# A change to a kernel

A Trainium2 kernel in Tile. Each change is traced through the code before it is run; then its result is given, and at the end why.

## The inputs

From the reference program:

~~~python
D_MODEL = 4096
BATCH = 1
SEQ = 256
DEPTH = 1
N_META = 16
ATTN_HEADS = 16
HEAD_DIM = 128
D_ATTN = ATTN_HEADS * HEAD_DIM
D_CONV = D_MODEL - D_ATTN
CONV_GROUPS = 16
CONV_WIDTH = 3
D_MIX = D_ATTN + D_CONV
D_IN = 4 * D_ATTN + 4 * D_CONV
Q_BLOCK = 128
EPS = 1e-6
kernel_name = "hymba_stickbreak_shortconv_hybrid"
_drawn_inputs = setup_inputs
def setup_inputs(seed: int = 0) -> dict:
    key = jax.random.key(seed)
    ks = jax.random.split(key, 10)
    f32 = jnp.float32
    x = jax.random.normal(ks[0], (BATCH, SEQ, D_MODEL), f32)
    meta_tokens = jax.random.normal(ks[1], (N_META, D_MODEL), f32)
    norm_g = 1.0 + 0.01 * jax.random.normal(ks[2], (DEPTH, D_MODEL), f32)
    w_in = jax.random.normal(ks[3], (DEPTH, D_MODEL, D_IN), f32) * (D_MODEL ** -0.5)
    conv_w = jax.random.normal(ks[4], (DEPTH, CONV_WIDTH, D_CONV), f32) * (CONV_WIDTH ** -0.5)
    attn_norm_g = 1.0 + 0.01 * jax.random.normal(ks[5], (DEPTH, D_ATTN), f32)
    conv_norm_g = 1.0 + 0.01 * jax.random.normal(ks[6], (DEPTH, D_CONV), f32)
    w_out = jax.random.normal(ks[7], (DEPTH, D_MIX, D_MODEL), f32) * (D_MIX ** -0.5)
    final_norm_g = 1.0 + 0.01 * jax.random.normal(ks[8], (D_MODEL,), f32)
    return {"x": x, "meta_tokens": meta_tokens, "norm_g": norm_g, "w_in": w_in,
            "conv_w": conv_w, "attn_norm_g": attn_norm_g, "conv_norm_g": conv_norm_g,
            "w_out": w_out, "final_norm_g": final_norm_g}
def setup_inputs(seed=0):
    import zlib
    import numpy as np
    out = dict(_drawn_inputs(seed))
    spreads = {}
    factors = {'norm_g': 4.176, 'attn_norm_g': 8.0, 'conv_norm_g': 8.0, 'final_norm_g': 5.659}
    for name, (base, spread) in spreads.items():
        noise = np.random.default_rng([zlib.crc32(name.encode()), seed]).standard_normal(out[name].shape)
        drawn = base * np.exp(spread * noise) if base else spread * noise
        out[name] = __import__('jax').numpy.asarray(drawn.astype(out[name].dtype))
    for name, factor in factors.items():
        out[name] = (out[name] * factor).astype(out[name].dtype)
    return out
~~~

## The kernel

This version passes the check below.

~~~python
import math
from contextlib import ExitStack
import concourse.bass as bass
import concourse.tile as tile
from concourse import mybir
from concourse._compat import with_exitstack
F32 = mybir.dt.float32
F32R = mybir.dt.float32r
I32 = mybir.dt.int32
AF = mybir.ActivationFunctionType
ALU = mybir.AluOpType
AX = mybir.AxisListType
P = 128
D = 4096
KC = D // P
SEQ = 256
META = 16
L = SEQ + META
XROW = 320
HEADS = 16
UNITS = 32
UNITS_PER = 16
GROUPS = 8
EPS = 1e-6
ZW = 416
NEG = -1.0e30
SEED = float(0x5F1FFFF9)
NA = 2.38924456
NB = 0.703952253
RS = -0.375 * NB
WARM = 10
LOADS, SPLITS, RING = 7, 4, 6
HELD = (1, 4, 7, 10, 13)
LENT = (2, 0, 5, 3, 8, 6, 11, 9, 14, 12, 15)
SJ = (2, 0, 1, 5, 3, 4, 8, 6, 7, 11, 9, 10, 14, 12, 13, 15)
BARE = (10, 13)
OUT_ORDERS = (
    (0, 1, 2, 3, 4, 5, 6, 7, 8, 12, 9, 14, 10, 15, 11, 13),
    (0, 1, 2, 3, 8, 4, 9, 5, 10, 6, 11, 7, 12, 14, 13, 15),
    (0, 1, 8, 2, 9, 3, 10, 4, 11, 5, 12, 6, 13, 7, 14, 15),
    (0, 1, 8, 2, 9, 3, 10, 4, 11, 5, 12, 6, 13, 7, 14, 15),
)
OUT_SJ = (8, 9, 10, 11, 12, 13)
MIXED = {(0, "A"): 1, (1, "B"): 2, (3, "A"): 3, (6, "B"): 4, (7, "B"): 6, (10, "A"): 5}
def hwid(g):
    return 384 if g == GROUPS + 3 else 512
def sevens(g):
    return OUT_SJ[1:3] if g == GROUPS else OUT_SJ if g > GROUPS else SJ if g else ()
def seven(g, j):
    return j in sevens(g)
def in_pieces():
    out, zone = [], []
    def pair(g, j):
        for q in "ABTU" if seven(g, j) else "AB":
            out.append((q, g, j))
    def block(u, b, kcs):
        for kc in kcs:
            out.append(("p", (u, b), kc))
    def blocks_of(g, pairs):
        return [(2 * g + u, b, kcs) for u, b in pairs for kcs in ((0, 1), (2, 3))]
    first = ((0, 0), (0, 1), (0, 2), (0, 3), (1, 0), (1, 1), (1, 2))
    last = ((1, 3),)
    for g in range(GROUPS):
        if g:
            for t in blocks_of(g - 1, last):
                block(*t)
        else:
            for j in range(KC // 2):
                pair(g, j)
                if 4 <= j < 13:
                    out.append(("x", j - 4))
        zone += [("R", g)] * (len(out) - len(zone))
        todo = blocks_of(g, first)
        for c, j in enumerate(sevens(g)):
            pair(g, j)
            if c not in BARE:
                block(*todo.pop(0))
        for t in todo:
            block(*t)
        zone += [("S", g)] * (len(out) - len(zone))
    for i, t in enumerate(blocks_of(GROUPS - 1, last)):
        block(*t)
        if i:
            out.append(("m", 0))
    zone += [("Z", GROUPS - 1)] * (len(out) - len(zone))
    return out, zone
G0, CW0, AG0, CG0, NPAR = 0, 32, 80, 96, 112
@with_exitstack
def kernel_body(ctx, tc, xt, xin, xm, par, fg, w1, w2, out):
    nc = tc.nc
    const = ctx.enter_context(tc.tile_pool(name="const", bufs=1))
    wk = ctx.enter_context(tc.tile_pool(name="wk", bufs=1))
    wp = ctx.enter_context(tc.tile_pool(name="wp", bufs=4))
    wp.tile([P, 56], F32, name="pad_w", bufs=1)
    wk.tile([P, 46], F32, name="pad_wk")
    pp = ctx.enter_context(tc.tile_pool(name="pp", bufs=1, space=bass.MemoryType.PSUM))
    dp = ctx.enter_context(tc.tile_pool(name="dp", bufs=1, space=bass.MemoryType.DRAM))
    turn = [0]
    free = [[4, 5, 6, 7]]
    hd = {}
    def bank(nm, i=None):
        if i is None:
            i = free[0][turn[0] % len(free[0])]
            turn[0] += 1
        return pp.tile([P, 512], F32, tag=f"b{i}", name=nm)
    ones = wk.tile([P, P], F32, tag="zl0", name="ones")
    nc.vector.memset(ones, 1.0 / P)
    warm = bank("warm")
    for _ in range(WARM):
        nc.tensor.matmul(out=warm[:, :P], lhsT=ones, rhs=ones, start=True, stop=True)
    pt = const.tile([P, NPAR], F32, name="pt")
    nc.sync.dma_start(out=pt, in_=par)
    pieces, zone = in_pieces()
    ends, fin, top = {}, {}, {}
    for i, p in enumerate(pieces):
        if p[0] == "p":
            ends[p[1]] = i
        elif p[0] in "ABTU":
            top[p[1]] = i
        if p[0] == "p" and zone[i][0] == "S":
            fin[p[1][0] // 2] = i
    n1 = len(pieces)
    for g in range(GROUPS, GROUPS + 4):
        for at_, j in enumerate(OUT_ORDERS[g - GROUPS]):
            for q in "ABTU" if seven(g, j) else "AB":
                pieces.append((q, g, j))
                if g == GROUPS and (at_, q) in MIXED:
                    pieces.append(("m", MIXED[at_, q]))
                if g == GROUPS + 1 and (at_, q) == (4, "A"):
                    pieces.append(("k", 6))
        fin[g] = len(pieces) - 1
    for kc in range(8):
        pieces.append(("o", 8, kc))
    n = len(pieces)
    real = [i for i, p in enumerate(pieces) if p[0] in "ABTUpo"]
    nth = {i: sum(k < i for k in real) for i in range(n)}
    where, c1, c2 = {}, 0, 0
    for i, p in enumerate(pieces):
        if p[0] in "pAB" and i < n1:
            where[i] = w1[c1]
            c1 += 1
        elif p[0] in "ABo":
            where[i] = w2[c2]
            c2 += 1
    sumd = {j: dp.tile([P, 2, 4, P], F32, name=f"sumd{j}") for j in LENT}
    mixd = [dp.tile([P, 4, SEQ], F32, name=f"mixd{g}") for g in range(GROUPS - 1)]
    ident = const.tile([P, P], F32, name="ident")
    nc.vector.memset(ident, 0.0)
    nc.gpsimd.affine_select(out=ident, in_=ident, pattern=[[-1, P]], compare_op=ALU.not_equal, fill=1.0,
                            base=0, channel_multiplier=1)
    eight = const.tile([P, META], F32, name="eight")
    nc.vector.memset(eight, 1.0)
    nc.gpsimd.affine_select(out=eight, in_=eight, pattern=[[-8, META]], compare_op=ALU.is_ge, fill=0.0,
                            base=0, channel_multiplier=1)
    nc.gpsimd.affine_select(out=eight, in_=eight, pattern=[[8, META]], compare_op=ALU.is_ge, fill=0.0,
                            base=7, channel_multiplier=-1)
    at = const.tile([P, 4 * P], F32, name="at")
    nc.vector.memset(at[:, :P], 0.0)
    a3 = const.tile([META, P], F32, name="a3")
    nc.vector.memset(a3, 0.0)
    zmask = const.tile([P, L], F32, name="zmask")
    nc.vector.memset(zmask, 0.0)
    nc.gpsimd.affine_select(out=zmask[:, L - P:], in_=zmask[:, L - P:], pattern=[[-1, P]],
                            compare_op=ALU.is_gt, fill=NEG, base=0, channel_multiplier=1)
    half = const.tile([P, 1], F32, name="half")
    nc.vector.memset(half, 0.5)
    rstd = const.tile([P, L], F32, name="rstd")
    rstd2 = const.tile([P, SEQ + 2], F32, name="rstd2")
    rt = const.tile([P, 2], F32, name="rt")
    rq = const.tile([P, 2], F32, name="rq")
    rt2 = const.tile([P, 2], F32, name="rt2")
    fac = const.tile([P, 8], F32, name="fac")
    sq9 = const.tile([P, 9], F32, name="sq9")
    def rsqrt_raw(src, n, eps, x, y, t):
        v = nc.vector
        v.tensor_scalar(out=x, in0=src, scalar1=1.0 / n, scalar2=eps, op0=ALU.mult, op1=ALU.add)
        v.tensor_scalar(out=y.bitcast(I32), in0=x.bitcast(I32), scalar1=-0.5, scalar2=SEED,
                        op0=ALU.mult, op1=ALU.add)
        v.tensor_tensor(out=t, in0=y, in1=y, op=ALU.mult)
        v.tensor_tensor(out=t, in0=t, in1=x, op=ALU.mult)
        v.scalar_tensor_tensor(out=y, in0=t, scalar=-NA, in1=y, op0=ALU.add, op1=ALU.mult)
        v.scalar_tensor_tensor(out=t, in0=y, scalar=NB * NB, in1=y, op0=ALU.mult, op1=ALU.mult)
        v.tensor_tensor(out=t, in0=t, in1=x, op=ALU.mult)
        v.scalar_tensor_tensor(out=t, in0=t, scalar=-10.0 / 3.0, in1=t, op0=ALU.add, op1=ALU.mult)
        v.scalar_tensor_tensor(out=y, in0=t, scalar=5.0, in1=y, op0=ALU.add, op1=ALU.mult)
        return y
    def small(nm):
        return [wk.tile([P, 8], F32, tag=f"sm{i}", name=f"{nm}{i}") for i in range(3)]
    xctx = ExitStack()
    xp = xctx.enter_context(tc.tile_pool(name="xp", bufs=1, side="right"))
    xs = [xp.tile([P, 4, 2, XROW], F32R, name=f"xs{j}") for j in range(8)]
    xp.tile([P, 40], F32, name="pad_x")
    sctx = ExitStack()
    sp = sctx.enter_context(tc.tile_pool(name="sp", bufs=1))
    S = {j: sp.tile([P, 2, 4, P], F32R, name=f"sum{j}") for j in HELD}
    xr = {}
    def load_x(j, parts=1):
        t = wk.tile([P, 2, L], F32, tag="cb0" if j % 2 else "cq", name=f"xr{j}")
        for i in range(parts):
            c = slice(2 * i // parts, 2 * (i + 1) // parts)
            nc.sync.dma_start(out=t[:, c, :], in_=xt[:, 2 * j + c.start:2 * j + c.stop, :])
        xr[j] = t
    def prep_x(j, parts=1):
        t = xr.pop(j)
        x = xs[j // 2][:, 2 * (j % 2):2 * (j % 2) + 2, :, :L]
        for i in range(2):
            g = pt[:, G0 + 2 * j + i:G0 + 2 * j + i + 1]
            if i or parts == 2:
                nc.vector.tensor_scalar(out=t[:, i, :], in0=t[:, i, :], scalar1=g, scalar2=None, op0=ALU.mult)
            else:
                nc.scalar.mul(out=t[:, i, :], in_=t[:, i, :], mul=g)
            if parts == 2:
                nc.scalar.copy(out=x[:, i, 0, :], in_=t[:, i, :])
                nc.vector.tensor_tensor(out=x[:, i, 1, :], in0=t[:, i, :], in1=x[:, i, 0, :].bitcast(F32), op=ALU.subtract)
        if parts == 1:
            nc.scalar.copy(out=x[:, :, 0, :], in_=t)
            nc.vector.tensor_tensor(out=x[:, :, 1, :], in0=t, in1=x[:, :, 0, :].bitcast(F32), op=ALU.subtract)
        if j in HELD:
            token_sums(S[j], t[:, :, META:], j)
    def lent(j):
        return sp.tile([P, 2, 4, P], F32R, tag="lent", name=f"lent{j}", bufs=2)
    def late_sums(j):
        x = xs[j // 2][:, 2 * (j % 2):2 * (j % 2) + 2, :, META:L].bitcast(F32)
        t = wk.tile([P, 2, SEQ], F32, tag="cb1", name=f"xt{j}")
        nc.vector.tensor_tensor(out=t, in0=x[:, :, 0], in1=x[:, :, 1], op=ALU.add)
        d = lent(j)
        f = raw_sums(t, j)
        yield 3
        nc.scalar.copy(out=d[:, 0], in_=f)
        yield 1
        nc.vector.tensor_tensor(out=d[:, 1], in0=f, in1=d[:, 0].bitcast(F32), op=ALU.subtract)
        yield 1
        nc.sync.dma_start(out=sumd[j], in_=d.bitcast(F32))
    def kept_sums(d, t, j):
        f = raw_sums(t, f"o{j}", V)
        yield 1
        nc.scalar.copy(out=d[:, 0], in_=f)
        yield 1
        nc.vector.tensor_tensor(out=d[:, 1], in0=f, in1=d[:, 0].bitcast(F32), op=ALU.subtract)
    def raw_sums(t, j, v=nc.gpsimd):
        a11, a21 = t[:, 0, :P], t[:, 0, P:]
        a12, a22 = t[:, 1, :P], t[:, 1, P:]
        f = wk.tile([P, 4, P], F32, tag="u2", name=f"sf{j}", bufs=2)
        v.tensor_tensor(out=f[:, 0, :], in0=a21, in1=a22, op=ALU.subtract)
        v.tensor_tensor(out=f[:, 2, :], in0=a11, in1=a21, op=ALU.subtract)
        v.tensor_tensor(out=f[:, 1, :], in0=f[:, 0, :], in1=a11, op=ALU.subtract)
        v.tensor_tensor(out=f[:, 3, :], in0=a12, in1=f[:, 1, :], op=ALU.add)
        return f
    def token_sums(dst, t, j):
        f = raw_sums(t, j)
        nc.scalar.copy(out=dst[:, 0], in_=f)
        nc.vector.tensor_tensor(out=dst[:, 1], in0=f, in1=dst[:, 0].bitcast(F32), op=ALU.subtract)
    mixh, mixl = [], []
    def open_mix(g0):
        if g0 == 0:
            sctx.close()
        mixp = ctx.enter_context(tc.tile_pool(name=f"mixp{g0}", bufs=1))
        mixh.extend(mixp.tile([P, 4, SEQ], F32R, name=f"mixh{g}") for g in range(g0, g0 + 4))
        mixl.extend(mixp.tile([P, 4, SEQ], F32R, name=f"mixl{g}") for g in range(g0, g0 + 4))
    raws, splits, S2 = {}, {}, {}
    def load(i):
        p = pieces[i]
        if p[0] in "TU":
            return
        if p[:2] == ("A", 0) and p[2] > 0:
            load_x(p[2])
        if p[0] == "A" and 0 < p[1] < GROUPS and p[2] in LENT and seven(*p[1:]):
            S[p[2]] = lent(p[2])
            nc.sync.dma_start(out=S[p[2]].bitcast(F32), in_=sumd[p[2]])
        t = wp.tile([P, 1024], F32, tag="raw", name=f"raw{i}", bufs=5)
        raws[i] = t
        if p[0] == "x":
            if p[1] < 8:
                r, c = divmod(p[1], 4)
                nc.sync.dma_start(out=t, in_=xin[r * P:(r + 1) * P, c * 1024:(c + 1) * 1024])
            else:
                nc.sync.dma_start(out=t[:, :512], in_=xm)
        elif p[0] in "mk":
            nc.sync.dma_start(out=t.rearrange("p (a b) -> p a b", a=4), in_=mixd[p[1]])
        elif i < 2:
            for h in range(2):
                nc.sync.dma_start(out=t[:, 512 * h:512 * h + 512], in_=where[i][:, 512 * h:512 * h + 512])
                if i == 0 and h == 0:
                    nc.sync.dma_start(out=xr[0][:, 1:, :], in_=xt[:, 1:2, :])
        else:
            w = 2 * hwid(p[1]) if p[0] in "AB" else 1024
            nc.sync.dma_start(out=t[:, :w], in_=where[i][:, :w])
    sums = {}
    def split(i):
        p = pieces[i]
        if p[:2] == ("A", 0):
            prep_x(p[2], 2 if p[2] == 0 else 1)
        parts = 2 if i < 2 else 1
        if p[0] == "x":
            t = raws.pop(i)
            w = 1024 if p[1] < 8 else 512
            nc.scalar.activation(out=t[:, :w], in_=t[:, :w], func=AF.Square, accum_out=sq9[:, p[1]:p[1] + 1])
            return
        if p[0] in "mk":
            t = raws.pop(i).rearrange("p (a b) -> p a b", a=4)
            if p[0] == "k":
                for q in range(2):
                    S2[12 + q] = wk.tile([P, 2, 4, P], F32R, tag="cb0" if q else "cq", name=f"osum{12 + q}")
                    later(now[0], kept_sums, S2[12 + q], t[:, 2 * q:2 * q + 2], 12 + q)
                return
            h, lo = mixh[p[1]], mixl[p[1]]
            nc.scalar.copy(out=h, in_=t)
            for q in range(2):
                j = 2 * p[1] + q
                if j in OUT_SJ and j < 12:
                    S2[j] = fgs["pool"].tile([P, 2, 4, P], F32R, tag=f"keep{j - 8}", name=f"osum{j}")
                    later(now[0], kept_sums, S2[j], t[:, 2 * q:2 * q + 2], j)
            return lambda: nc.vector.tensor_tensor(out=lo, in0=t, in1=h.bitcast(F32), op=ALU.subtract)
        t = sums.pop(p) if p[0] in "TU" else raws.pop(i)
        two = p[0] in "AB" and seven(p[1], p[2])
        hw = hwid(p[1]) if p[0] in "ABTU" else 512
        w = hw if two and p[0] == "B" else 2 * hw
        if n - 8 <= i < n - RING:
            h, lo = (fgs["pool"].tile([P, 1024], F32R, tag=f"keep{2 * (i - n + 8) + q}", name=f"keep{i}_{q}")
                     for q in range(2))
        else:
            h = wp.tile([P, 1024], F32R, tag="wh", name=f"wh{i}", bufs=RING)
            lo = wp.tile([P, 1024], F32R, tag="wl", name=f"wl{i}", bufs=RING)
        splits[i] = (h, lo)
        def low(c):
            nc.vector.tensor_tensor(out=lo[:, c], in0=t[:, c], in1=h[:, c].bitcast(F32), op=ALU.subtract)
        for q in range(parts):
            c = slice(q * w // parts, (q + 1) * w // parts)
            nc.scalar.copy(out=h[:, c], in_=t[:, c])
            if parts == 2:
                low(c)
        if parts == 2:
            return
        if two and p[0] == "A":
            sums[p] = t
        elif two:
            s = wp.tile([P, 1024], F32, tag="tt", name=f"t{i}", bufs=1)
            sums[("T",) + p[1:]], sums[("U",) + p[1:]] = s, t
        def rest():
            if not two or p[0] == "A":
                low(slice(0, w))
                return
            a = sums.pop(("A",) + p[1:])
            c1, c2 = slice(0, hw), slice(hw, 2 * hw)
            nc.vector.tensor_tensor(out=s[:, :2 * hw].rearrange("p (a b) -> p a b", a=2),
                                    in0=a[:, :2 * hw].rearrange("p (a b) -> p a b", a=2),
                                    in1=t[:, c2].unsqueeze(1).broadcast_to([P, 2, hw]), op=ALU.add)
            nc.vector.tensor_tensor(out=t[:, c2], in0=a[:, c2], in1=s[:, c1], op=ALU.add)
            low(c1)
            nc.vector.tensor_tensor(out=t[:, c1], in0=t[:, c1], in1=t[:, c2], op=ALU.add)
        return rest
    psum = {}
    def mm_k(ps, b, k, h, lo):
        x = xs[k // 4][:, k % 4, :, :L]
        s = 0 if b < 2 else META - 2
        o = ps[:, s:L]
        nc.tensor.matmul(out=o, lhsT=h, rhs=x[:, 0, s:], start=k == 0, stop=False)
        nc.tensor.matmul(out=o, lhsT=h, rhs=x[:, 1, s:], start=False, stop=False)
        nc.tensor.matmul(out=o, lhsT=lo, rhs=x[:, 0, s:], start=False, stop=k == KC - 1)
    def mm_p(key, j, a, h, lo):
        o = psum[key][:, :hwid(key[0])]
        last = left[key] == 1
        nc.tensor.matmul(out=o, lhsT=a[1], rhs=h, start=key not in begun, stop=False)
        begun.add(key)
        nc.tensor.matmul(out=o, lhsT=a[0], rhs=h, start=False, stop=False)
        nc.tensor.matmul(out=o, lhsT=a[0], rhs=lo, start=False, stop=last)
        left[key] -= 1
    begun, left = set(), {}
    D11, D12, D21, D22, P1, P5, P7, P6 = range(8)
    USES = {"A": (P1, D12), "B": (D11,), "T": (P5, P7), "U": (D21, P6)}
    def works(i):
        _, g, j = pieces[i]
        lo_, hi_ = slice(0, hwid(g)), slice(hwid(g), 2 * hwid(g))
        def a(t, kk):
            k = 2 * j + kk
            if g >= GROUPS:
                return [m[k // 4][:, k % 4, t * P:(t + 1) * P] for m in (mixh, mixl)]
            return [xs[k // 4][:, k % 4, q, META + t * P:META + (t + 1) * P] for q in range(2)]
        if not seven(g, j):
            return {"A": ((D11, a(0, 0), lo_), (D21, a(1, 0), lo_), (D12, a(0, 1), hi_), (D22, a(1, 1), hi_)),
                    "B": ((D11, a(0, 1), lo_), (D21, a(1, 1), lo_), (D12, a(0, 0), hi_), (D22, a(1, 0), hi_))}
        def s(q):
            t = (S2 if g >= GROUPS else S)[j]
            return [t[:, 0, q - 1], t[:, 1, q - 1]]
        return {"A": ((D12, s(4), hi_), (P1, a(0, 0), lo_)), "B": ((D11, a(0, 1), lo_),),
                "T": ((P5, s(1), lo_), (P7, s(3), hi_)), "U": ((D21, a(1, 1), lo_), (P6, s(2), hi_))}
    for q, g, j in (p for p in pieces if p[0] in "ABTU"):
        for o in USES[q] if seven(g, j) else (D11, D21, D12, D22):
            left[g, o] = left.get((g, o), 0) + 1
    def mm_in(i):
        p = pieces[i]
        if p[0] in "xmk":
            return
        wh, wl = splits.pop(i)
        if p[0] == "p":
            _, (u, b), kc = p
            if kc == 0:
                psum[u, b, "p"] = bank(f"mm{u}_{b}", block_bank(i))
            for kk in range(8):
                c = slice(kk * P, (kk + 1) * P)
                mm_k(psum[u, b, "p"], b, kc * 8 + kk, wh[:, c], wl[:, c])
            return
        for q, st, c in works(i)[p[0]]:
            key = p[1], q
            if key not in begun:
                psum[key] = bank(f"P{q}_{p[1]}", (q + 4 * p[1]) % 8)
            mm_p(key, p[2], st, wh[:, c], wl[:, c])
    def block_bank(i):
        kind, g = zone[i]
        (u, b), d = pieces[i][1], 4 * (g % 2)
        if kind == "R":
            return d + 2
        if kind == "Z":
            return d
        return d + D22 if g else (4, 5, 6, 0, 1, 2, 4)[4 * u + b]
    def spare(i):
        kind, g = zone[i] if i < n1 else ("Z", GROUPS - 1)
        d = 4 * (g % 2)
        if kind == "R":
            return [d + 3, 7 - d] if g else [7]
        if kind == "Z":
            return [d + 3, d + 1, d + 2]
        return [d + D22] if g else [7]
    tasks, now = [], [0]
    def later(at, fn, *args):
        tasks.append((at, fn, args))
    def run_tasks(i):
        while True:
            ready = [t for t in tasks if t[0] <= i]
            if not ready:
                return
            t = min(ready, key=lambda t: t[0])
            tasks.remove(t)
            g = t[2] if t[1] is None else t[1](*t[2])
            if g is not None:
                k = next(g, None)
                if k is not None:
                    tasks.append((after(i, k), None, g))
    V, A, G, T = nc.vector, nc.scalar, nc.gpsimd, nc.tensor
    def finish_stats():
        sst = wk.tile([P, 8], F32, tag="sm3", name="sst")
        V.tensor_reduce(out=sst[:, 0:1], in_=sq9[:, 0:4], axis=AX.X, op=ALU.add)
        V.tensor_reduce(out=sst[:, 1:2], in_=sq9[:, 4:8], axis=AX.X, op=ALU.add)
        V.tensor_copy(out=sst[:, 2:3], in_=sq9[:, 8:9])
        rep = wk.tile([P, 3, P], F32, tag="u2", name="rep", bufs=2)
        for i in range(3):
            V.tensor_scalar(out=rep[:, i, :], in0=ones, scalar1=sst[:, i:i + 1], scalar2=None, op0=ALU.mult)
        ss = bank("ss_x")
        T.matmul(out=ss[:, :META], lhsT=rep[:, 2, :], rhs=eight, start=True, stop=True)
        T.matmul(out=ss[:, META:META + P], lhsT=rep[:, 0, :], rhs=ident, start=True, stop=True)
        T.matmul(out=ss[:, META + P:L], lhsT=rep[:, 1, :], rhs=ident, start=True, stop=True)
        x, y, t = (wk.tile([P, L], F32, tag=q, name=f"st{q}", bufs=2 if q == "u2" else 1) for q in ("u2", "zl0", "kT1"))
        u = rsqrt_raw(ss[:, :L], 32, EPS, x, y, t)
        V.tensor_scalar(out=rstd, in0=u, scalar1=RS, scalar2=None, op0=ALU.mult)
        V.tensor_tensor(out=rstd2, in0=rstd[:, META - 2:], in1=rstd[:, META - 2:], op=ALU.mult)
        u = rsqrt_raw(sst[:, :2], D, EPS, *(q[:, :2] for q in small("rt")))
        V.tensor_scalar(out=rt, in0=u, scalar1=RS, scalar2=None, op0=ALU.mult)
        V.tensor_scalar(out=rq, in0=rt, scalar1=1.0 / math.sqrt(P), scalar2=None, op0=ALU.mult)
        V.tensor_tensor(out=rt2, in0=rt, in1=rt, op=ALU.mult)
        for q in range(4):
            V.tensor_scalar(out=fac[:, 2 * q:2 * q + 2], in0=rt if q < 2 else rt2, scalar1=RS, scalar2=None,
                            op0=ALU.mult)
    def blocks(dst, src, n, i, engines):
        d = dst.rearrange("p (c x) -> p c x", c=n)
        s = src.rearrange("p (c x) -> p c x", c=n)
        for j in range(4):
            e = engines[(i + j) % len(engines)]
            e(out=d[32 * j:32 * j + 32, :, 32 * i:32 * i + 32], in_=s[32 * i:32 * i + 32, :, 32 * j:32 * j + 32])
    cy = {}
    def k_block(u, src):
        kt = wk.tile([P, L], F32, tag=f"kT{u % 2}", name=f"kT{u}")
        V.tensor_tensor(out=kt, in0=src, in1=rstd, op=ALU.mult)
        hd[u, "k"] = kt
    def v_block(u, src, at_, at2):
        vt = wk.tile([P, 448], F32, tag="zm", name=f"vt{u}")
        G.memset(vt[:, L:L + META], 0.0)
        V.tensor_tensor(out=vt[:, :L], in0=src, in1=rstd, op=ALU.mult)
        def vtrans():
            y = wk.tile([P, 416], F32, tag="zs", name=f"yv{u}")
            V.transpose(out=y[:, :L + META], in_=vt[:, :L + META])
            later(at2, vcopies, y)
        def vcopies(y):
            vv = wk.tile([P, 2 * P], F32, tag=f"vv{u % 2}", name=f"vv{u}")
            for i, k in enumerate((0, 1, 1, 1) if u < 2 else (0, 0, "p", "U") if u % 2 else (0, 0, "p", "p")):
                if k:
                    yield k
                blocks(vv, y[:, :2 * P], 2, i, (A.copy,))
            yield 1 if u < 2 else "p" if u % 2 else "U"
            v3 = wk.tile([META, P], F32, tag=f"v3{u % 2}", name=f"v3{u}")
            for i in range(4):
                A.copy(out=v3[:, 32 * i:32 * i + 32], in_=y[32 * i:32 * i + META, 2 * P:2 * P + 32])
            hd[u, "v"] = (vv, v3)
        later(at_, vtrans)
    def c_block(u, src):
        c = wk.tile([P, SEQ + 2], F32, tag="cc", name=f"cc{u}")
        V.tensor_tensor(out=c, in0=src, in1=rstd2, op=ALU.mult)
        hd[u, "c"] = c
    def h_block(u, src, at_):
        c = hd.pop((u, "c"))
        V.tensor_tensor(out=c, in0=src, in1=c, op=ALU.mult)
        def conv():
            y = wk.tile([P, SEQ], F32, tag=f"cy{u % 2}", name=f"cy{u}")
            w = [pt[:, CW0 + 3 * u + i:CW0 + 3 * u + i + 1] for i in range(3)]
            A.mul(out=y, in_=c[:, 0:SEQ], mul=w[0])
            yield "p"
            V.scalar_tensor_tensor(out=y, in0=c[:, 1:SEQ + 1], scalar=w[1], in1=y, op0=ALU.mult, op1=ALU.add)
            V.scalar_tensor_tensor(out=y, in0=c[:, 2:SEQ + 2], scalar=w[2], in1=y, op0=ALU.mult, op1=ALU.add)
            cy[u] = y
        later(at_, conv)
    def plain_block(u, b, e):
        ps = psum.pop((u, b, "p"))
        if b == 0:
            k_block(u, ps[:, :L])
        elif b == 1:
            g = u // 2
            v_block(u, ps[:, :L], *((after(e, 1), after(e, 2)) if not g else
                                    (slot(g, 13, "U"), slot(g + 1, 0, "U") if u < 15 else slot(g, 14, "U")) if u % 2 else
                                    (slot(g, 8, "p"), slot(g, 10, "U"))))
        elif b == 2:
            c_block(u, ps[:, META - 2:L])
        else:
            h_block(u, ps[:, META - 2:L], slot(u // 2 + 1, 1, "U") if u % 2 and u < 15 else
                    slot(u // 2, 8, "U") if u % 2 == 0 and u else after(e, 1 if u else 8))
    gr = {}
    def evict(g):
        s = gr[g] = {}
        cq = s["cq"] = wk.tile([P, 2, 512], F32, tag="cq", name=f"cq{g}")
        cb = s["cb"] = wk.tile([P, 2, 512], F32, tag=f"cb{g % 2}", name=f"cb{g}")
        d11, d21, d12 = (psum.pop((g, q)) for q in (D11, D21, D12))
        if g:
            p1, p5, p7, p6 = (psum.pop((g, q)) for q in (P1, P5, P7, P6))
            A.copy(out=cq[:, 0], in_=p1)
            for o, x, y, op in ((cb[:, 0], p6, cq[:, 0], ALU.add), (cq[:, 1], p7, cb[:, 0], ALU.add),
                                (cq[:, 0], d11, cq[:, 0], ALU.add), (cb[:, 1], p5, cq[:, 1], ALU.subtract),
                                (cq[:, 1], d21, cq[:, 1], ALU.add), (cb[:, 0], p5, cb[:, 0], ALU.subtract),
                                (cb[:, 0], d12, cb[:, 0], ALU.add)):
                V.tensor_tensor(out=o, in0=x, in1=y, op=op)
        else:
            for x, o in ((d11, cq[:, 0]), (d21, cq[:, 1]), (d12, cb[:, 0]), (psum.pop((g, D22)), cb[:, 1])):
                A.copy(out=o, in_=x)
        for c, q in (("cq", "h"), ("cb", "c")):
            v = s[c].rearrange("p t (u w x) -> p t u w x", u=2, w=2)
            s[q] = v[:, :, :, 0, :], v[:, :, :, 1, :]
    def silu(g, q):
        z = gr[g][q][1]
        s = wk.tile([P, 2, 2, P], F32, tag="u2", name=f"sg{q}{g}", bufs=2)
        for t in range(2):
            A.activation(out=s[:, t], in_=z[:, t], func=AF.Sigmoid, scale=rt[:, t:t + 1])
            G.tensor_tensor(out=z[:, t], in0=z[:, t], in1=s[:, t], op=ALU.mult)
    def conv_out(g):
        bb, z = gr[g]["c"]
        for t in range(2):
            G.tensor_tensor(out=z[:, t], in0=z[:, t], in1=bb[:, t], op=ALU.mult)
            for u in range(2):
                y = cy[2 * g + u].rearrange("p (t x) -> p t x", t=2)
                G.tensor_tensor(out=z[:, t, u], in0=z[:, t, u], in1=y[:, t], op=ALU.mult)
    def squares(g, q):
        y = gr[g][q][1]
        if "ss" not in gr[g]:
            gr[g]["ss"] = wk.tile([P, 8], F32, tag="sm3", name=f"ss{g}")
        ss = gr[g]["ss"]
        j = wk.tile([P, P], F32, tag="junk", name=f"j{q}{g}")
        f = 0 if q == "h" else 4
        for t in range(2):
            if t and q == "c":
                yield "U"
            for u in range(2):
                c = f + 2 * u + t
                A.activation(out=j, in_=y[:, t, u], func=AF.Square, scale=(rt if q == "h" else rt2)[:, t:t + 1],
                             accum_out=ss[:, c:c + 1])
    def norm(g):
        ss = gr[g]["ss"]
        r = rsqrt_raw(ss, P, EPS, *small(f"n{g}_"))
        V.tensor_tensor(out=ss, in0=r, in1=fac, op=ALU.mult)
        for f, q in ((0, "h"), (4, "c")):
            if q == "h":
                yield "U"
            y = gr[g][q][1]
            for t in range(2):
                for u in range(2):
                    c = f + 2 * u + t
                    A.mul(out=y[:, t, u], in_=y[:, t, u], mul=ss[:, c:c + 1])
    def mix_t(g, q, u, o):
        y = gr[g][q][1]
        for t in range(2):
            T.transpose(out=o[:, t * P:(t + 1) * P], in_=y[:, t, u], identity=ident)
    def mix_out(g, q, us, o):
        m0 = 0 if q == "h" else 2
        gc = AG0 if q == "h" else CG0
        for i, u in enumerate(us):
            p = o[:, i * SEQ:(i + 1) * SEQ]
            gn = pt[:, gc + 2 * g + u:gc + 2 * g + u + 1]
            if g < GROUPS - 1:
                m = wk.tile([P, SEQ], F32, tag="u2", name=f"mf{q}{g}_{u}", bufs=2)
                A.mul(out=m, in_=p, mul=gn)
                A.dma_start(out=mixd[g][:, m0 + u, :], in_=m)
            else:
                h, lo = mixh[g][:, m0 + u, :], mixl[g][:, m0 + u, :]
                A.mul(out=h, in_=p, mul=gn)
                V.scalar_tensor_tensor(out=lo, in0=p, scalar=gn, in1=h.bitcast(F32), op0=ALU.mult, op1=ALU.subtract)
    def q_t(g):
        q = gr[g]["h"][0]
        o = bank(f"qT{g}", free[0][0] if g < GROUPS - 1 else free[0][2])
        for u in range(2):
            for t in range(2):
                c = (2 * u + t) * P
                T.transpose(out=o[:, c:c + P], in_=q[:, t, u], identity=ident)
        yield 1
        A.copy(out=q, in_=o.rearrange("p (u t x) -> p t u x", u=2, t=2))
    def scores(g):
        q = gr[g]["h"][0]
        z, zm, l = {}, {}, {}
        for u in range(2):
            kt = hd[2 * g + u, "k"]
            z[u] = bank(f"z{g}_{u}", free[0][u])
            T.matmul(out=z[u][:, :144], lhsT=q[:, 0, u], rhs=kt[:, :144], start=True, stop=True)
            T.matmul(out=z[u][:, 144:ZW], lhsT=q[:, 1, u], rhs=kt, start=True, stop=True)
        yield 1
        for u in range(2):
            zm[u] = (wk.tile([P, 512], F32, tag="u2", name=f"zm{g}_{u}", bufs=2) if u else
                     wk.tile([P, 448], F32, tag="zm", name=f"zm{g}_{u}"))[:, :ZW]
            l[u] = wk.tile([P, 448], F32, tag=f"zl{u}", name=f"zl{g}_{u}")[:, :ZW]
            V.scalar_tensor_tensor(out=zm[u][:, :144], in0=z[u][:, :144], scalar=rq[:, 0:1], in1=zmask[:, P:],
                                   op0=ALU.mult, op1=ALU.add)
            V.scalar_tensor_tensor(out=zm[u][:, 144:], in0=z[u][:, 144:ZW], scalar=rq[:, 1:2], in1=zmask,
                                   op0=ALU.mult, op1=ALU.add)
            A.activation(out=l[u], in_=zm[u], func=AF.Abs)
        for u in range(2):
            A.activation(out=l[u], in_=l[u], func=AF.Tanh, scale=0.5)
        yield 1
        for u in range(2):
            A.activation(out=l[u], in_=l[u], func=AF.Ln, scale=0.5, bias=half)
            gr[g]["z", u] = zm[u], l[u]
    def weights(g, u):
        zm, l = gr[g].pop(("z", u))
        s = wk.tile([P, 416], F32, tag="zs", name=f"zs{g}_{u}")
        A.activation(out=s, in_=zm, func=AF.Relu)
        yield "p"
        for c, n in ((0, 144), (144, L)):
            V.tensor_tensor_scan(out=l[:, c:c + n][:, ::-1], data0=s[:, c:c + n][:, ::-1],
                                 data1=l[:, c:c + n][:, ::-1], initial=0.0, op0=ALU.add, op1=ALU.subtract)
        V.tensor_tensor(out=s, in0=zm, in1=l, op=ALU.subtract)
        yield "p" if u else "U"
        za = wk.tile([P, 512], F32, tag="u2", name=f"za{g}_{u}", bufs=2) if u else wk.tile([P, 448], F32, tag="zm", name=f"za{g}_{u}")
        za = za[:, :448]
        G.memset(za[:, 3 * P:], 0.0)
        a = za[:, P:3 * P].rearrange("p (a b) -> p a b", a=2)
        A.activation(out=a, in_=s[:, :288].rearrange("p (a b) -> p a b", a=2)[:, :, :P], func=AF.Exp)
        A.activation(out=za[:, :P], in_=s[:, 272:400], func=AF.Exp)
        A.activation(out=za[:, 3 * P:3 * P + META], in_=s[:, P:P + META], func=AF.Exp)
        A.activation(out=za[:, 3 * P + 32:3 * P + 32 + META], in_=s[:, 400:], func=AF.Exp)
        gr[g]["za", u] = za
    def trans(g, u):
        za = gr[g].pop(("za", u))
        y = wk.tile([P, 448], F32, tag=f"zl{u}", name=f"ya{g}_{u}")
        V.transpose(out=y, in_=za)
        last = g == GROUPS - 1
        for i in range(4):
            if i != 1 and not (last and i == 3):
                yield 1 if last else "UUpU"[i]
            blocks(at[:, P:], y[:, :3 * P], 3, i, (A.copy, V.tensor_copy) if last else (A.copy,))
        A.copy(out=at[:META, P - META:P], in_=y[96:96 + META, 400:416])
        A.copy(out=a3[:, P - META:], in_=y[96:96 + META, 432:448])
    def po_mm(g, u, o):
        vv, v3 = hd[2 * g + u, "v"]
        T.matmul(out=o[:, :P], lhsT=at[:, 2 * P:3 * P], rhs=vv[:, :P], start=True, stop=False)
        T.matmul(out=o[:, :P], lhsT=at[:, :P], rhs=vv[:, P:], start=False, stop=True)
        T.matmul(out=o[:, P:SEQ], lhsT=at[:, 3 * P:], rhs=vv[:, :P], start=True, stop=False)
        T.matmul(out=o[:, P:SEQ], lhsT=at[:, P:2 * P], rhs=vv[:, P:], start=False, stop=False)
        T.matmul(out=o[:, P:SEQ], lhsT=a3, rhs=v3, start=False, stop=True)
    def po_out(g, u, o):
        gt = gr[g]["h"][1][:, :, u]
        V.tensor_tensor(out=gt, in0=o[:, :SEQ].rearrange("p (t x) -> p t x", t=2), in1=gt, op=ALU.mult)
    def conv_t(us):
        o = bank(f"ct{us[0]}")
        for n, u in enumerate(us):
            for t in range(2):
                T.transpose(out=o[:, n * SEQ + t * P:n * SEQ + (t + 1) * P], in_=cy[u][:, t * P:(t + 1) * P], identity=ident)
        yield 1
        for n, u in enumerate(us):
            A.copy(out=cy[u], in_=o[:, n * SEQ:(n + 1) * SEQ])
    def po(g, u):
        o = bank(f"po{g}_{u}")
        po_mm(g, u, o)
        yield 1
        po_out(g, u, o)
    def mix(g, q):
        o = bank(f"mx{q}{g}")
        for u in range(2):
            mix_t(g, q, u, o[:, u * SEQ:(u + 1) * SEQ])
        yield 1
        mix_out(g, q, (0, 1), o)
    def after(i, k):
        if k in ("U", "p"):
            return next((j for j in range(i + 1, min(i + 12, n1)) if pieces[j][0] == k and (k == "U" or pieces[j][2] % 2 == 0)),
                        after(i, 1))
        return real[min(nth[i] + k, len(real) - 1)]
    def slot(g, c, q="B"):
        i = pieces.index(("A", g, sevens(g)[c]))
        return i + "ABTUpq".index(q)
    def plan_group(g):
        f = fin[g]
        e = ends[2 * g + 1, 3]
        end = g == GROUPS - 1
        later(after(f, 1), silu, g, "h")
        later(after(f, 2), q_t, g)
        later(after(f, 2), silu, g, "c")
        later(after(f, 4), scores, g)
        if not end:
            at_ = lambda c, q: slot(g + 1, c, q)
            later(at_(2, "U"), weights, g, 0)
            later(at_(3, "p"), weights, g, 1)
            later(at_(3, "p"), trans, g, 0)
            later(at_(4, "B"), conv_t, (2 * g, 2 * g + 1))
            later(at_(4, "U"), conv_out, g)
            later(at_(6, "B"), po, g, 0)
            later(at_(6, "T"), trans, g, 1)
            later(at_(7, "p"), squares, g, "c")
            later(at_(8, "B"), po, g, 1)
            later(at_(9, "U"), squares, g, "h")
            later(at_(11, "p"), norm, g)
            later(at_(13, "B"), mix, g, "h")
            later(at_(13, "U"), mix, g, "c")
            return
        later(after(f, 7), weights, g, 0)
        later(after(f, 10), weights, g, 1)
        later(after(f, 10), trans, g, 0)
        later(after(e, 5), conv_t, (2 * g, 2 * g + 1))
        later(after(e, 7), conv_out, g)
        later(after(f, 13), po, g, 0)
        later(after(f, 13), trans, g, 1)
        later(after(f, 17), po, g, 1)
        later(after(f, 17), squares, g, "c")
        later(after(f, 19), squares, g, "h")
        later(after(f, 20), norm, g)
        later(after(f, 22), mix, g, "h")
        later(after(f, 23), mix, g, "c")
    res, fgs, acc, sqs = [], {}, [], []
    def open_tail():
        hd["w_out"] = True
        xctx.close()
        open_mix(4)
        tp = ctx.enter_context(tc.tile_pool(name="tp", bufs=1, side="right"))
        res.extend(tp.tile([P, D], F32, name=f"res{t}") for t in range(2))
        acc.extend(tp.tile([P, 1], F32, name=f"acc{t}") for t in range(2))
        sqs.extend(tp.tile([P, 1], F32, name=f"sq{t}") for t in range(4))
        fgs["pool"] = tp
        for q in range(4):
            tp.tile([P, 1024], F32R, tag=f"keep{q}", name=f"none{q}")
        tp.tile([P, 22], F32, name="pad_k")
    def cols(nb):
        return (nb * 512, 512) if nb < 6 else (3072 + (nb - 6) * 384, 384 if nb < 8 else 256)
    def load_res(nb):
        c, w = cols(nb)
        for t in range(2):
            nc.sync.dma_start(out=res[t][:, c:c + w], in_=xin[t * P:(t + 1) * P, c:c + w])
        if nb % 2 == 0:
            fgs["tile"] = wk.tile([P, 1024], F32, tag="cb1", name=f"fg{nb}")
        o = 512 * (nb % 2)
        f = fgs["tile"][:, o:o + w]
        nc.sync.dma_start(out=f, in_=fg[:, c:c + w].broadcast_to([P, w]))
        fgs[nb] = f
    def out_sums(g):
        c, hw = 1024 * (g - GROUPS), hwid(g)
        p1, p5, p7, p6 = (psum.pop((g, q))[:, :hw] for q in (P1, P5, P7, P6))
        (r11, r12), (r21, r22) = ([res[t][:, c + hw * q:c + hw * q + hw] for q in range(2)] for t in range(2))
        s = wk.tile([P, 512], F32, tag="u2", name=f"os{g}", bufs=2)[:, :hw]
        A.copy(out=s, in_=p1)
        V.tensor_tensor(out=r11, in0=p1, in1=r11, op=ALU.add)
        V.tensor_tensor(out=s, in0=p6, in1=s, op=ALU.add)
        V.tensor_tensor(out=r12, in0=p5, in1=r12, op=ALU.add)
        V.tensor_tensor(out=r12, in0=r12, in1=s, op=ALU.subtract)
        V.tensor_tensor(out=s, in0=p7, in1=s, op=ALU.add)
        V.tensor_tensor(out=r22, in0=p5, in1=r22, op=ALU.add)
        V.tensor_tensor(out=r21, in0=r21, in1=s, op=ALU.add)
        V.tensor_tensor(out=r22, in0=r22, in1=s, op=ALU.subtract)
    def mm_out(i, ts):
        _, nb, kc = pieces[i]
        wh, wl = splits[i]
        _, w = cols(nb)
        nm = 1024 // w
        if kc == 0:
            for t in ts:
                psum["o", nb, t] = bank(f"mo{nb}_{t}")
        for t in ts:
            for kk in range(nm):
                m = nm * kc + kk
                h = wh[:, kk * w:(kk + 1) * w]
                lo = wl[:, kk * w:(kk + 1) * w]
                o = psum["o", nb, t][:, :w]
                mh = mixh[m // 4][:, m % 4, t * P:(t + 1) * P]
                ml = mixl[m // 4][:, m % 4, t * P:(t + 1) * P]
                T.matmul(out=o, lhsT=ml, rhs=h, start=m == 0, stop=False)
                T.matmul(out=o, lhsT=mh, rhs=h, start=False, stop=False)
                T.matmul(out=o, lhsT=mh, rhs=lo, start=False, stop=m == UNITS - 1)
    def out_block(nb, t):
        c, w = cols(nb)
        r = res[t][:, c:c + w]
        y = wk.tile([P, 512], F32, tag="u2", name=f"y{nb}_{t}", bufs=2)[:, :w]
        V.tensor_tensor(out=y, in0=psum.pop(("o", nb, t))[:, :w], in1=r, op=ALU.add)
        j = bank(f"junk{nb}_{t}")[:, :w] if nb == 8 else y
        if nb < 8:
            V.tensor_tensor(out=r, in0=y, in1=fgs[nb][:, :w], op=ALU.mult)
        q = (sqs[2 * (nb % 2) + t] if nb < 8 else sqs[t]) if nb else acc[t]
        A.activation(out=j, in_=y, func=AF.Square, accum_out=q)
        if nb == 8:
            V.tensor_tensor(out=r, in0=y, in1=fgs[nb][:, :w], op=ALU.mult)
        if 0 < nb < 8:
            later(after(now[0], 2 * (nb % 2) + t + 1), add_up, nb, t, q)
    def out_blocks(g):
        nb = 2 * (g - GROUPS)
        for q, b, t in ((D11, 0, 0), (D12, 1, 0), (D21, 0, 1), (D22, 1, 1)):
            psum["o", nb + b, t] = psum.pop((g, q))
        for b in range(2):
            for t in range(2):
                out_block(nb + b, t)
    def add_up(nb, t, q):
        V.tensor_tensor(out=acc[t], in0=acc[t], in1=q, op=ALU.add)
        if nb == 7:
            V.tensor_scalar(out=acc[t], in0=acc[t], scalar1=1.0 / D, scalar2=EPS, op0=ALU.mult, op1=ALU.add)
    def finish(t):
        x, xb, y, ys, u = (const.tile([P, 1], F32, name=f"fin{t}_{i}") for i in range(5))
        v = nc.vector
        v.scalar_tensor_tensor(out=x, in0=sqs[t], scalar=1.0 / D, in1=acc[t], op0=ALU.mult, op1=ALU.add)
        v.tensor_scalar(out=y.bitcast(I32), in0=x.bitcast(I32), scalar1=-0.5, scalar2=SEED,
                        op0=ALU.mult, op1=ALU.add)
        v.tensor_scalar(out=xb, in0=x, scalar1=NB * NB, scalar2=None, op0=ALU.mult)
        v.tensor_scalar(out=u, in0=y, scalar1=y, scalar2=x, op0=ALU.mult, op1=ALU.mult)
        v.tensor_scalar(out=y, in0=u, scalar1=-NA, scalar2=y, op0=ALU.add, op1=ALU.mult)
        v.tensor_scalar(out=u, in0=y, scalar1=y, scalar2=xb, op0=ALU.mult, op1=ALU.mult)
        v.tensor_scalar(out=ys, in0=y, scalar1=RS, scalar2=None, op0=ALU.mult)
        v.tensor_scalar(out=u, in0=u, scalar1=-10.0 / 3.0, scalar2=u, op0=ALU.add, op1=ALU.mult)
        v.tensor_scalar(out=u, in0=u, scalar1=5.0, scalar2=ys, op0=ALU.add, op1=ALU.mult)
        c = 0
        for w, eng in ((256, v), (512, nc.scalar), (1024, v), (1024, nc.scalar), (1280, v)):
            r = res[t][:, c:c + w]
            if eng is v:
                v.tensor_scalar(out=r, in0=r, scalar1=u, scalar2=None, op0=ALU.mult)
            else:
                nc.scalar.mul(out=r, in_=r, mul=u)
            nc.sync.dma_start(out=out[t * P:(t + 1) * P, c:c + w], in_=r)
            c += w
    load_x0 = wk.tile([P, 2, L], F32, tag="cq", name="xr0")
    nc.sync.dma_start(out=load_x0[:, :1, :], in_=xt[:, :1, :])
    xr[0] = load_x0
    loaded, halved = 0, 0
    for g in range(GROUPS):
        plan_group(g)
    for q, j in enumerate(LENT):
        later(after(top[0], 12 * q // 5 + 1), late_sums, j)
    tasks.sort(key=lambda t: t[0])
    later(top[0], finish_stats)
    rest = []
    def lows():
        while rest:
            rest.pop(0)()
    for i in range(1 - SPLITS, n):
        ahead = min(4, max(0, i - (n - 16) + 5))
        while loaded < min(i + LOADS + ahead + 1, n):
            load(loaded)
            loaded += 1
        until = min(i + SPLITS + ahead + 1, n)
        if i == top[0] + 1:
            fixed = ExitStack()
            fixed.enter_context(tc.manual_schedule())
        if i == n - 8:
            fixed.close()
        now[0] = i
        p = pieces[max(i, 0)]
        if i >= 0:
            if "all" not in hd:
                free[0] = spare(i)
            if i < n1 or p[0] in "ABTUmk":
                mm_in(i)
        while halved < until:
            lows()
            r = split(halved)
            halved += 1
            if r:
                rest.append(r)
        if i <= top[0]:
            lows()
        if i < 0:
            continue
        if i < n1:
            if p[0] == "p" and p[2] == 3:
                later(i + 1, plain_block, *p[1], i)
            if i in top.values():
                later(i + 1, evict, p[1])
                if p[1] == GROUPS - 1:
                    open_mix(0)
            if i == n1 - 1:
                open_tail()
        elif p[0] in "ABTUmk":
            g = p[1]
            if p[0] == "U" and p[2] == sevens(g)[-1]:
                later(i + 1, out_sums, g)
            for q, j in enumerate((9, 14) if g == GROUPS else (10, 6)):
                if p[0] == "B" and p[2] == j:
                    load_res(2 * (g - GROUPS) + q)
            if i == fin[g]:
                later(i + 1, out_blocks, g)
        elif p[0] == "o":
            if "all" not in hd:
                hd["all"], turn[0], free[0] = True, 0, list(range(8))
            _, nb, kc = p
            final = nb == 8
            mm_out(i, (0,) if final else (0, 1))
            if kc == 3:
                load_res(nb)
            if kc == 7:
                for t in (0,) if final else (0, 1):
                    out_block(nb, t)
        run_tasks(i)
        lows()
    assert not tasks
    finish(0)
    for i in range(n - 8, n):
        mm_out(i, (1,))
    out_block(8, 1)
    finish(1)
def _w1(w_in, np):
    w = w_in.reshape(KC, P, 8, HEADS, P).transpose(2, 3, 1, 0, 4)
    q, k, v, g, b, c, h, z = w
    kinds = (k, v, c, h)
    out = []
    for p in in_pieces()[0]:
        if p[0] in "AB":
            us = 2 * p[1], 2 * p[1] + 1
            n1 = [t[u] for u in us for t in (q, g)]
            n2 = [t[u] for u in us for t in (b, z)]
            k1, k2 = (2 * p[2], 2 * p[2] + 1)[::1 if p[0] == "A" else -1]
            out.append(np.concatenate([t[:, k1] for t in n1] + [t[:, k2] for t in n2], axis=1))
        elif p[0] == "p":
            (u, kind), kc = p[1:]
            out.append(kinds[kind][u][:, 8 * kc:8 * kc + 8].reshape(P, 1024))
    return np.ascontiguousarray(np.stack(out))
def kernel(**inputs):
    import numpy as np
    import concourse.bacc as bacc
    from concourse.bass_utils import run_bass_kernel_spmd
    x = np.ascontiguousarray(np.asarray(inputs["x"])[0])
    meta = np.asarray(inputs["meta_tokens"])
    w_in = np.asarray(inputs["w_in"])[0]
    w_out = np.asarray(inputs["w_out"])[0]
    xt = np.concatenate([meta, x], axis=0).T.reshape(KC, P, L).transpose(1, 0, 2)
    w1 = _w1(w_in, np)
    w = w_out.reshape(2, GROUPS, 2, P, D).transpose(1, 0, 2, 3, 4).reshape(UNITS, P, D)
    out = []
    for c in range(0, 4096, 1024):
        hw = hwid(GROUPS + c // 1024)
        for j in OUT_ORDERS[c // 1024]:
            m1, m2 = w[2 * j], w[2 * j + 1]
            for a, b in ((m1, m2), (m2, m1)):
                t = np.zeros((P, 1024), w.dtype)
                t[:, :2 * hw] = np.concatenate([a[:, c:c + hw], b[:, c + hw:c + 2 * hw]], axis=1)
                out.append(t)
    thin = w[:, :, 3840:].reshape(8, 4, P, 256).transpose(0, 2, 1, 3).reshape(8, P, 1024)
    w2 = np.concatenate([np.stack(out), thin], axis=0)
    par = np.concatenate([
        np.asarray(inputs["norm_g"])[0].reshape(KC, P).T,
        np.asarray(inputs["conv_w"])[0].reshape(3, HEADS, P).transpose(2, 1, 0).reshape(P, 48),
        np.asarray(inputs["attn_norm_g"])[0].reshape(HEADS, P).T,
        np.asarray(inputs["conv_norm_g"])[0].reshape(HEADS, P).T,
    ], axis=1)
    arrays = {
        "xt": np.ascontiguousarray(xt),
        "xin": x,
        "xm": np.ascontiguousarray(meta.reshape(P, 512)),
        "par": np.ascontiguousarray(par),
        "fg": np.ascontiguousarray(np.asarray(inputs["final_norm_g"]).reshape(1, D)),
        "w1": w1,
        "w2": w2,
    }
    nc = bacc.Bacc("TRN2", target_bir_lowering=False, num_devices=1, dynamic_dma_scratch_size=256)
    args = [nc.dram_tensor(n, a.shape, mybir.dt.from_np(a.dtype), kind="ExternalInput").ap()
            for n, a in arrays.items()]
    o = nc.dram_tensor("out", (SEQ, D), F32, kind="ExternalOutput").ap()
    with tile.TileContext(nc) as tc:
        kernel_body(tc, *args, o)
    r = run_bass_kernel_spmd(nc, [arrays], core_ids=[0])
    return r.results[0]["out"].reshape(1, SEQ, D)
~~~

## The check

Each version is built for the chip and then run in the instruction-level simulator with its race detector on. The run must end, and the outputs must be finite and agree with the reference within bounds. A version can fail by a data race, a semaphore race, a deadlock, NaN or inf, wrong values, a read of memory that it has not written, or a refusal by the build. The simulator fills memory that was never written with NaN and refuses most reads of bytes that still belong to an earlier tile. Tile gives a tile its slot at its first write; tiles of one tag take their slots in the order in which the code first writes them, while other ready work may be reordered; a deadlock over slots is found when the kernel is built.

## Change 1, to the kernel above

~~~diff
--- before.py
+++ after.py
@@ -435,7 +435,7 @@
             if g is not None:
                 k = next(g, None)
                 if k is not None:
-                    tasks.append((after(i, k), None, g))
+                    tasks.append((after(i, k) if k else i, None, g))
     V, A, G, T = nc.vector, nc.scalar, nc.gpsimd, nc.tensor
     def finish_stats():
         sst = wk.tile([P, 8], F32, tag="sm3", name="sst")
@@ -481,11 +481,11 @@
             later(at2, vcopies, y)
         def vcopies(y):
             vv = wk.tile([P, 2 * P], F32, tag=f"vv{u % 2}", name=f"vv{u}")
-            for i, k in enumerate((0, 1, 1, 1) if u < 2 else (0, 0, "p", "U") if u % 2 else (0, 0, "p", "p")):
+            for i, k in enumerate((0, 1, 1, 1) if u < 2 else (0, 0, "p", 1) if u % 2 else (0, 0, "p", "p")):
                 if k:
                     yield k
                 blocks(vv, y[:, :2 * P], 2, i, (A.copy,))
-            yield 1 if u < 2 else "p" if u % 2 else "U"
+            yield 1 if u < 2 else 0 if u % 2 else "p"
             v3 = wk.tile([META, P], F32, tag=f"v3{u % 2}", name=f"v3{u}")
             for i in range(4):
                 A.copy(out=v3[:, 32 * i:32 * i + 32], in_=y[32 * i:32 * i + META, 2 * P:2 * P + 32])
@@ -514,13 +514,13 @@
         elif b == 1:
             g = u // 2
             v_block(u, ps[:, :L], *((after(e, 1), after(e, 2)) if not g else
-                                    (slot(g, 13, "U"), slot(g + 1, 0, "U") if u < 15 else slot(g, 14, "U")) if u % 2 else
-                                    (slot(g, 8, "p"), slot(g, 10, "U"))))
+                                    ((slot(g, 14, "p"), slot(g + 1, 1, "U")) if u < 15 else (slot(g, 13, "U"), slot(g, 14, "U"))) if u % 2 else
+                                    (slot(g, 8, "p"), slot(g, 9, "U"))))
         elif b == 2:
             c_block(u, ps[:, META - 2:L])
         else:
-            h_block(u, ps[:, META - 2:L], slot(u // 2 + 1, 1, "U") if u % 2 and u < 15 else
-                    slot(u // 2, 8, "U") if u % 2 == 0 and u else after(e, 1 if u else 8))
+            h_block(u, ps[:, META - 2:L], slot(u // 2 + 1, 0, "p") if u % 2 and u < 15 else
+                    slot(u // 2, 11, "U") if u % 2 == 0 and u else after(e, 1 if u else 8))
     gr = {}
     def evict(g):
         s = gr[g] = {}
@@ -562,8 +562,6 @@
         j = wk.tile([P, P], F32, tag="junk", name=f"j{q}{g}")
         f = 0 if q == "h" else 4
         for t in range(2):
-            if t and q == "c":
-                yield "U"
             for u in range(2):
                 c = f + 2 * u + t
                 A.activation(out=j, in_=y[:, t, u], func=AF.Square, scale=(rt if q == "h" else rt2)[:, t:t + 1],
@@ -627,7 +625,7 @@
             A.activation(out=l[u], in_=zm[u], func=AF.Abs)
         for u in range(2):
             A.activation(out=l[u], in_=l[u], func=AF.Tanh, scale=0.5)
-        yield 1
+        yield 1 if g == GROUPS - 1 else "U"
         for u in range(2):
             A.activation(out=l[u], in_=l[u], func=AF.Ln, scale=0.5, bias=half)
             gr[g]["z", u] = zm[u], l[u]
@@ -715,10 +713,10 @@
             later(at_(4, "U"), conv_out, g)
             later(at_(6, "B"), po, g, 0)
             later(at_(6, "T"), trans, g, 1)
-            later(at_(7, "p"), squares, g, "c")
+            later(at_(7, "U"), squares, g, "c")
             later(at_(8, "B"), po, g, 1)
-            later(at_(9, "U"), squares, g, "h")
-            later(at_(11, "p"), norm, g)
+            later(at_(8, "U"), squares, g, "h")
+            later(at_(9, "p"), norm, g)
             later(at_(13, "B"), mix, g, "h")
             later(at_(13, "U"), mix, g, "c")
             return
~~~

### Trace

1. Hunks in order.
   - `run_tasks`: a yielded 0 re-queues at the present piece `i`.
   - `vcopies`: new waits before the last `blocks` and before `v3` (tags vv, v3, reads of `zs`).
   - `v_block` times: `vtrans` and `vcopies` move (tags zm, zs).
   - `h_block` times: `conv` moves (tags cc, cy).
   - `squares`: its yield goes (tags sm3, junk).
   - `scores`: the Ln step moves to a "U" for g < 7 (tags zl0, zl1).
   - `plan_group`: `squares` c at 7U, `squares` h at 8U, `norm` at 9p.
   No shape, bank or DRAM index changes.

2. Piece layout for g = 1..7. Each position c of `SJ` gives A, B, T, U, then two p pieces (called p and q here) unless c is 10 or 13. Fourteen half-blocks fall on c = 0..9, 11, 12, 14, 15: (2g,0) on 0-1, (2g,1) on 2-3, (2g,2) on 4-5, (2g,3) on 6-7, (2g+1,0) on 8-9, (2g+1,1) on 11-12, (2g+1,2) on 14-15. Block (2g+1,3) takes four p pieces before c0 of g+1. In every half-block p has an even kc and q an odd one. `plain_block` runs one piece after a block ends.

3. Can yield 0 loop or be lost? `after(i, k) if k else i` puts (i, None, g) in the list, and `while True` picks it up because `t[0] <= i`. `next(g, None)` then runs the `v3` copies and returns None. Strings are truthy, and other yields are 1 or 3. It ends in the same pass. `squares` is no longer a generator, so its call returns None and `if g is not None` skips it. The two loops have already run by then.

4. Tag zm, one slot, under the fixed order from group 1 on. Does an older tile get read after a newer one is written?
   - Even u = 2g: `vt` is written at c4A, after `za` of weights(g-1,0), written at c3U, was transposed at c3p. `vtrans` reads `vt` at c8p.
   - Odd u = 2g+1, u < 15: `vt` at c13A, read at `slot(g, 14, "p")`, which is c14p.
   - The next zm tile is that of `scores(g)`. It starts at the fourth leading p and writes after `yield 1`, at c0A of g+1. 14p precedes that.
   - u = 15: `vtrans` stays at 13U.
   The lifetimes stay disjoint.

5. Tag zs, one slot.
   - weights(g-1,0): `s` from c2U to c3U. weights(g-1,1): from c3p through c4p to c5p.
   - Even `yv`: written c8p. `vcopies` starts c9U with i = 0 and 1. The "p" goes to c9p (kc 2). The next "p" lies 10 pieces on at c11p, inside the window `range(i + 1, min(i + 12, n1))`. The last "p" is c12p, where `v3` reads `y`.
   - Odd `yv`: written c14p, after c12p. Copies run at (g+1, 1U) and 1p. `yield 1` gives 1q, and yield 0 puts `v3` at 1q too. The next zs tile is weights(g,0) at 2U, two positions of margin being cut to T and U's neighbourhood but still after 1q.
   - u = 15: written 13U, copied 14U, 14p, 14q; weights(7,0) comes after f + 7.
   Among the `yv` tiles odd `yv` is the tightest case, and order holds.

6. Do vv and v3 overwrite live values? vv0 for u = 2g is written from c9U; its previous tile was read by po(g-1,0) at c6B. vv1 for u = 2g+1 is written from (g+1, 1U), and its former reader was po(g-1,1) at (g, 8B). For the new values, `hd[u, "v"]` of even u is set at c12p and used at (g+1, 6B). That of odd u is set at (g+1, 1q) and used at (g+1, 8B). For u = 15 it is set at 14q and used after f + 17. `hd` has each key before `po_mm` looks for it. u = 0 and 1 keep their old times and yields, except that the tuple is chosen by `if not g` as before.

7. Tag cc and the conv. Even u > 0: `c_block` at c6A, `h_block` at c8A, and now the A.mul at c11U with the two V ops at c11p. The next cc tile is that of `c_block(2g+1)`, after c15q, so `c` is not taken early. Odd u < 15: `h_block` at (g+1, 0A), mul at 0p, V ops at 1p; the next cc tile is at 6A. `h_block` enters the conv task before 0p arrives, at 0A.
   cy0 is rewritten at c11U, and its prior tile was last read by `conv_out(g-1)` at c4U. cy1 is rewritten at (g+1, 0p), its prior tile last read at (g, 4U). `cy[u]` is set at 11p or 1p, before `conv_t` at 4B of the following or same group. u = 1 follows the odd line; u = 0 and 15 keep theirs. This closes for all heads.

8. Ln at "U" instead of one piece on. scores(g): matmuls at the fourth leading p, masks, Abs and Tanh at 0A, Ln at 0U. `weights` pops `("z", u)` at 2U for u = 0 and at 3p for u = 1. `gr[g]["z", u]` exists by then. `l` holds zl0 and zl1; the next zl tiles are `ya`, from `trans` at 3p and 6T. The banks `z[u]` are still read at 0A, so no bank lifetime grows. g = 7 keeps 1.

9. Statistics. Does any square read a value not final? `squares` c at 7U reads z after `conv_out` at 4U. Both t columns are now written there, columns 4..7 of `ss`. `po(g,1)` runs its matmuls at 8B, yields 1, and `po_out` writes `gt` at 8T. `squares` h at 8U reads it next, filling 0..3. `norm` at 9p sees all eight columns. It yields "U" to 10U, where the muls use `ss`; `mix` starts 13B. For g = 7, `squares` c runs whole at f + 17, after `conv_out` near f + 11, and h is at f + 19, after `po_out` at f + 18. `ss` of the next group is first written a group later, so sm3 is free. Tag junk has only dead writes.

10. Engine order. The Trainium skill's Vector page ("The DRAIN you can't avoid") says a same-engine read after write still needs a semaphore. These moved instructions keep their tiles as operands inside Tile, which traces that dependence, so moving the first reader closer to its writer (8T to 8U) leaves the edge in place. No task changed here calls `bank` without an index at a new time, so `turn` rotates as before. u2 allocations (`silu`, `scores`, `weights`, `mix_out`) also keep their order.

11. Weighing. The riskiest new access is the odd `v3` read of `yv` in zs; yield 0 places it at 1q, ahead of the `s` write at `at_(2, "U")`. The 8U square after 8T's `po_out` is the second, closed by `yield 1` in `po`. No new operand or arithmetic appears. The forecast is that the run ends with the same values in a different order of issue.

Verdict before the run: it passes the check (chance of passing: 95 in 100).

### Result

The version passed the check.

## Why change 1 passed

A near version deadlocked:

~~~text
DeadlockException: Deadlock detected!
Tile za1_0_4536 (needed by I-4537, InstMemset from kernel.py::644) is waiting for a slot of tag 'zm' of pool 'wk' (bufs=1); all of that tag's slots are held by zm1_0_4133.
Tile zs1_0_4414 (needed by I-4415, InstActivation from kernel.py::635) is waiting for a slot of tag 'zs' of pool 'wk' (bufs=1); all of that tag's slots are held by yv3_3822.
Tile raw197_4524 (needed by I-4525, InstDMACopy from kernel.py::287) is waiting for a slot of tag 'raw' of pool 'wp' (bufs=5); all of that tag's slots are held by raw188_4371, raw191_4402, raw192_4429, raw193_4465, raw194_4495.
[cut]
~~~

From that version to this one:

~~~diff
--- before.py
+++ after.py
@@ -482,5 +482,5 @@
         def vcopies(y):
             vv = wk.tile([P, 2 * P], F32, tag=f"vv{u % 2}", name=f"vv{u}")
-            for i, k in enumerate((0, 1, 1, 1) if u < 2 else (0, 0, "p", "U") if u % 2 else (0, 0, "p", "p")):
+            for i, k in enumerate((0, 1, 1, 1) if u < 2 else (0, 0, "p", 1) if u % 2 else (0, 0, "p", "p")):
                 if k:
                     yield k
~~~

The weakest place is the read of `yv3` in tag `zs`, which has one slot. For odd u from 3 to 13, `vcopies` starts at position 1's U of group g+1. It copies i = 0 and 1 there and i = 2 at that position's p piece. This version yields 1 before i = 3, so it runs at the next piece, the q piece. `yield 1 if u < 2 else 0 if u % 2 else "p"` puts the `v3` copies there too. `later(at_(2, "U"), weights, g, 0)` claims `zs` four pieces later.

The near version yields "U" instead. From 1p the next U is position 2's, exactly where `weights` is due. `weights` was listed by `plan_group`, while the resumed generator was appended later. `min` takes the first of equal times, so the Relu into `zs1_0_4414` is written ahead of the last reads of `yv3_3822`. Those reads likely then wait behind it on the same ScalarE queue, so the slot is never released. The message names exactly this pair. The waits for `za1_0_4536` and `raw197_4524` are likely consequences.

The deciding rule comes from the code and the message: under the fixed order, when both are on one engine's queue, a one-slot tag's old tile needs its last reader written before the next tile's first write.

On a chip. No chip run of this version is shown, and a pass in the simulator leaves that open.

The trace in hindsight. The forecast was right. Step 5 decided it: it put the last reads of odd `yv` at 1q, before the `zs` write at 2U, and called this the tightest case among the `yv` tiles; the near version's message names this pair. One phrase there is false: "two positions of margin being cut to T and U's neighbourhood". Before the change `v3` ran at 1p, five pieces ahead of 2U; now it runs at 1q, four pieces ahead. The piece places recounted in steps 2, 4, 6, 7, 8 and 9 agree with the code. The result settles the doubts over zm, vv, cc and zl in the simulator. The trace did not examine ties in `run_tasks`, which decide the near version. No step rested on left-out lines.

To carry over. When a yield in a piece-scheduled generator changes, resolve each symbolic wait to its piece and compare the last read of a one-slot tile with the next tile's first write. If both fall on one piece, work out which task the list order runs first.
